# A change to a kernel

A Trainium2 kernel in raw Bass. Each change is traced through the code before it is run; then its result is given, and at the end why.

## The inputs

From the reference program:

~~~python
D_MODEL = 2048
BATCH = 1
SEQ = 512
DEPTH = 1
CHUNK = 64
HEAD_DIM = 64
EPS = 1e-6
MASK_VALUE = -1e30
A_Q_HEADS = 16
A_KV_HEADS = 4
A_GROUP = A_Q_HEADS // A_KV_HEADS
A_WINDOW = 128
A_WINDOW_CHUNKS = A_WINDOW // CHUNK
ROPE_THETA = 500000.0
ROT_DIM = HEAD_DIM // 4
B_HEADS = 16
B_LEFT_CHUNKS = 8
B_BAND = (B_LEFT_CHUNKS + 1) * CHUNK
REL_MIN = -(CHUNK - 1)
REL_MAX = 256
N_REL = REL_MAX - REL_MIN + 1
A_Q_W = A_Q_HEADS * HEAD_DIM
A_KV_W = A_KV_HEADS * HEAD_DIM
B_W = B_HEADS * HEAD_DIM
IN_W = A_Q_W + 2 * A_KV_W + 3 * B_W + 2 * D_MODEL
PEER_HEADS = 8
PEER_KEYS = 128
PEER_EXPERTS = PEER_KEYS * PEER_KEYS
PEER_QDIM = 256
PEER_HALF = PEER_QDIM // 2
PEER_TOPK = 16
TOKEN_BLOCK = 128
kernel_name = "hybrid_swa_sink_chunkrel_peer"
_drawn_inputs = setup_inputs
def setup_inputs(seed: int = 0) -> dict:
    key = jax.random.key(seed)
    ks = jax.random.split(key, 20)
    f32 = jnp.float32
    nrm = lambda k, shape, sc: jax.random.normal(k, shape, f32) * sc
    L = DEPTH
    return {
        'x': nrm(ks[0], (BATCH, SEQ, D_MODEL), 1.0),
        'norm1_gain': 1.0 + nrm(ks[1], (L, D_MODEL), 0.02),
        'w_in': nrm(ks[2], (L, D_MODEL, IN_W), D_MODEL ** -0.5),
        'b_gate': nrm(ks[3], (L, 2 * D_MODEL), 0.02),
        'q_norm_a': 1.0 + nrm(ks[4], (L, HEAD_DIM), 0.02),
        'k_norm_a': 1.0 + nrm(ks[5], (L, HEAD_DIM), 0.02),
        'attn_sinks': nrm(ks[6], (L, A_Q_HEADS), 0.5),
        'q_norm_b': 1.0 + nrm(ks[7], (L, HEAD_DIM), 0.02),
        'k_norm_b': 1.0 + nrm(ks[8], (L, HEAD_DIM), 0.02),
        'rel_bias': nrm(ks[9], (L, B_HEADS, N_REL), 0.1),
        'w_branch_a': nrm(ks[10], (L, A_Q_W, D_MODEL), A_Q_W ** -0.5),
        'w_branch_b': nrm(ks[11], (L, B_W, D_MODEL), B_W ** -0.5),
        'w_out': nrm(ks[12], (L, D_MODEL, D_MODEL), D_MODEL ** -0.5),
        'norm2_gain': 1.0 + nrm(ks[13], (L, D_MODEL), 0.02),
        'peer_w_query': nrm(ks[14], (L, D_MODEL, PEER_HEADS * PEER_QDIM), D_MODEL ** -0.5),
        'peer_sub_keys1': nrm(ks[15], (L, PEER_HEADS, PEER_KEYS, PEER_HALF), PEER_HALF ** -0.5),
        'peer_sub_keys2': nrm(ks[16], (L, PEER_HEADS, PEER_KEYS, PEER_HALF), PEER_HALF ** -0.5),
        'peer_down': nrm(ks[17], (L, PEER_EXPERTS, D_MODEL), D_MODEL ** -0.5),
        'peer_up': nrm(ks[18], (L, PEER_EXPERTS, D_MODEL), PEER_HEADS ** -0.5),
    }
def setup_inputs(seed=0):
    import zlib
    import numpy as np
    out = dict(_drawn_inputs(seed))
    spreads = {}
    factors = {'norm1_gain': 4.901,
     'b_gate': 8.0,
     'q_norm_a': 8.0,
     'k_norm_a': 7.778,
     'attn_sinks': 8.0,
     'q_norm_b': 8.0,
     'k_norm_b': 8.0,
     'rel_bias': 3.658,
     'norm2_gain': 8.0}
    for name, (base, spread) in spreads.items():
        noise = np.random.default_rng([zlib.crc32(name.encode()), seed]).standard_normal(out[name].shape)
        drawn = base * np.exp(spread * noise) if base else spread * noise
        out[name] = __import__('jax').numpy.asarray(drawn.astype(out[name].dtype))
    for name, factor in factors.items():
        out[name] = (out[name] * factor).astype(out[name].dtype)
    return out
~~~

## The kernel

This version passes the check below. Parts that the changes do not touch are left out, as marked.

~~~python
import numpy as np
import concourse.bass as bass
from concourse import mybir
from contextlib import ExitStack
D = 2048
S = 512
P = 128
CT = D // P
TT = S // P
HD = 64
EPS = 1e-6
A_PAIRS = 8
B_PAIRS = 8
A_QW, A_KVW, B_W = 1024, 256, 1024
N_GATE = 2 * CT
HEADS = 8
TOPK = 16
KEYS = 128
EXPERT_TILES = 128
GROUPS = EXPERT_TILES // 4
B_PRE = 0
B_ATT_A = 5
B_ATT_B = B_ATT_A + 4 * 7
B_EPI = B_ATT_B + 4 * 8
B_BRANCH = B_EPI + 3
B_OUT = B_BRANCH + 16
B_QUERY = B_OUT + 16
B_DOWN = B_QUERY + 16
B_UP = B_DOWN + EXPERT_TILES
N_BLOCKS = B_UP + 4 * GROUPS
DOWN_TOPK = 11
GATE_GROUPS = 16
GT = S // GATE_GROUPS
MAIN, AUX, SC, TR, YB = 0, 2, 3, 5, 7
F32, F32R, U32 = mybir.dt.float32, mybir.dt.float32r, mybir.dt.uint32
ACT = mybir.ActivationFunctionType
ALU = mybir.AluOpType
AX = mybir.AxisListType.X
C_G1, C_G2, C_BG, C_QA, C_KA, C_QB, C_KB, C_SINK, C_EPS, N_COLS = 0, 16, 32, 64, 65, 66, 67, 68, 84, 85
def need(eng, sem, value):
    if not (isinstance(value, int) and value <= 0):
        eng.wait_ge(sem, value)
def repeat(eng, n, body, first=0):
    body(first)
    if n - first == 2:
        body(first + 1)
    elif n - first > 2:
        with eng.Fori(first + 1, n) as i:
            body(i)
def build(nc, x_t, w_stream, small, keys_t, rel_ext, consts, out):
    ctx = ExitStack()
    with ctx:
        sem = lambda name: ctx.enter_context(nc.semaphore(name))
        K = 1024
        BASE = 16512
        def at(name, kb, cols, dt=F32):
            return nc.alloc_sbuf_tensor_at(name, [P, cols], dt, offset=BASE + int(kb * K))
        raw = [at(f"w_raw{s}", 8 * s, 2048) for s in range(2)]
        whi = [at(f"w_hi{s}", 16 + 8 * s, 2048, F32R) for s in range(2)]
        wlo = [at(f"w_lo{s}", 32 + 8 * s, 2048, F32R) for s in range(2)]
        cst = at("cst", 48, 6 * 128)
        ident, head_ones, rot_t, ones = (cst[:, 128 * k:128 * k + 128] for k in range(4))
        mask_a = at("mask_a", 51, 256)
        iota = at("iota", 52, 128)
        cols = at("cols", 52.5, N_COLS)
        qscaled = at("qscaled", 52.875, 2)
        xn_hi, xn_lo = at("xn_hi", 53, CT * S, F32R), at("xn_lo", 85, CT * S, F32R)
        y_hi, y_lo = at("y_hi", 53, CT * S, F32R), at("y_lo", 85, CT * S, F32R)
        h = at("h", 53, CT * S)
        s_all = at("s_all", 85, TT * 16 * KEYS)
        gate_buf = at("gate_buf", 85, KEYS * GT)
        oh2 = [at(f"oh2_{s}", 101 + 2 * s, 512, F32R) for s in range(2)]
        oh1 = at("oh1", 105, 512)
        g_oh = [at(f"g_oh_{s}", 107 + 4 * s, 1024, F32R) for s in range(2)]
        g_part = [at(f"g_part{s}", kb, 512) for s, kb in enumerate((115, 205))]
        act_hi = [at(f"act_hi{s}", 85 + 8 * s, 4 * S, F32R) for s in range(2)]
        act_lo = [at(f"act_lo{s}", 101 + 8 * s, 4 * S, F32R) for s in range(2)]
        x_raw = at("x_raw", 117, CT * S)
        y_all = at("y_all", 117, CT * S)
        mix_hi, mix_lo = at("mix_hi", 117, CT * S, F32R), at("mix_lo", 149, CT * S, F32R)
        hn_hi, hn_lo = at("hn_hi", 117, CT * S, F32R), at("hn_lo", 149, CT * S, F32R)
        q_st, k_st, q_at, k_at = (at(n, 149 + 2 * k, S) for k, n in enumerate(["q_st", "k_st", "q_at", "k_at"]))
        v_raw, v_st, v_at = (at(n, 157 + 2 * k, S) for k, n in enumerate(["v_raw", "v_st", "v_at"]))
        g_raw = [at(f"g_raw{s}", 163 + 2 * s, S) for s in range(3)]
# ... lines 85 to 88 left out
        bias = [at(f"bias{s}", 189 + 2 * s, S) for s in range(2)]
# ... lines 90 to 96 left out
        m1 = [at(f"m1_{s}", 197 + 2 * s, S) for s in range(2)]
        m2 = [at(f"m2_{s}", 201 + 2 * s, S) for s in range(2)]
        ss2, sq2, diag = (at(n, 181 + 2 * k, S) for k, n in enumerate(["ss2", "sq2", "diag"]))
        mean2, root2, newt2 = (at(n, 187 + k / 32, TT) for k, n in enumerate(["mean2", "root2", "newt2"]))
        keys = at("keys", 191, 16 * KEYS)
        q_sb = [at(f"q_sb{s}", 199 + 2 * s, S) for s in range(2)]
        hn_t = [at(f"hn_t{s}", 199 + 2 * s, S) for s in range(4)]
        gel_all = at("gel_all", 181, 4 * S)
        gel = [gel_all[:, S * s:S * (s + 1)] for s in range(4)]
        tk_in, tk_m, cand, cand_m, eq, prod = (
# ... lines 107 to 117 left out
        ps = ctx.enter_context(nc.psum_tensor("ps", [P, 8, 512], F32))
        bias_skew = nc.dram_tensor("bias_skew", [16, P * 640], F32).ap()
        gate_dram = nc.dram_tensor("gate_dram", [N_GATE, P, S], F32).ap()
        gel_dram = nc.dram_tensor("gel_dram", [GROUPS, P, 4 * S], F32).ap()
        g_dram = nc.dram_tensor("g_dram", [GATE_GROUPS, P, KEYS * GT], F32).ap()
# ... lines 123 to 127 left out
        hi_ready, lo_ready = sem("w_hi_ready"), sem("w_lo_ready")
        quarters = sem("mm_quarters")
        sq_acc, xsq, ss_mm = sem("sq_summed"), sem("x_squared"), sem("sum_over_features")
        x_log, x_guess, eps_ready = sem("x_log"), sem("x_rstd_guess"), sem("x_eps_ready")
        xhi_ready, xlo_ready = sem("x_hi_ready"), sem("x_lo_ready")
        hlo_pool = sem("hn_lo_odd_tiles")
        mean_ready, v_scaled = sem("mean_square_ready"), sem("values_scaled")
        qs_ready = sem("gains_scaled")
        tile_out = sem("tile_out")
# ... lines 137 to 146 left out
        gb_ready, sig_ready, mix_done = sem("gate_biased"), sem("gate_sigmoid"), sem("mix_done")
        xh_in, h_done, ss2_done, ss2_mm, y02 = sem("x_again"), sem("h_done"), sem("h_squares"), sem("h_sum"), sem("h_root")
        diag_ready, rstd2_mm = sem("h_rstd_diagonal"), sem("h_rstd_spread")
        hs_ready, hhi_ready, hlo_ready = sem("h_scaled"), sem("hn_hi_ready"), sem("hn_lo_ready")
        keys_in, qsb_ready, ks_mm, sall = sem("keys_in"), sem("query_sb"), sem("key_scores_mm"), sem("key_scores")
        gel_done, gel_out = sem("gelu_done"), sem("gelu_stored")
        tv_sub, tv_exp, tk_done, tk_tr = sem("top_shifted"), sem("top_exp"), sem("topk_done"), sem("topk_transposed")
# ... lines 154 to 159 left out
        def raw_count(base, j, i, per=4):
            return 16 * ((base + j) // 2 + 1) + 8 * per * i
        def skewed(head):
            return bias_skew[head, 127:127 + P * 639].rearrange("(p c) -> p c", c=639)[:, 0:512]
        @block.sync
        def _(sp):
            def load_x(k):
                sp.dma_start(x_raw[:, 2048 * k:2048 * (k + 1)], x_t[:, 2048 * k:2048 * (k + 1)]).then_inc(s_x[k], 16)
            sp.dma_start(raw[0][:, :], w_stream[0]).then_inc(raw_in[0], 16)
            load_x(0)
            load_x(1)
            load_x(2)
            sp.dma_start(raw[1][:, :], w_stream[1]).then_inc(raw_in[1], 16)
            load_x(3)
            def load(i):
                for s in range(2):
                    need(sp, hi_ready, 2 * i + s - 1)
                    need(sp, lo_ready, 2 * i + s - 1)
                    src = w_stream[2 * i + s] if isinstance(i, int) else w_stream[bass.ds(2 * i + s, 1)].rearrange("a p c -> (a p) c")
                    sp.dma_start(raw[s][:, :], src).then_inc(raw_in[s], 16)
            repeat(sp, N_BLOCKS // 2, load, 1)
            for f in range(CT):
                sp.wait_ge(acc_done, CT * (GROUPS - 1) + f + 1)
                sp.dma_start(out[:, S * f:S * (f + 1)], h[:, S * f:S * (f + 1)]).then_inc(s_out, 16)
            sp.wait_ge(s_out, 16 * CT)
        @block.gpsimd
        def _(pool):
            def split(i):
                for s in range(1 if isinstance(i, int) and i == 0 else 0, 2):
                    pool.wait_ge(hi_ready, 2 * i + s + 1)
                    nc.gpsimd.tensor_tensor(wlo[s][:, :], raw[s][:, :], whi[s][:, :].bitcast(F32),
                                            ALU.subtract).then_inc(lo_ready, 1)
            def low_odd(ring, hi_, lo_, hi_done, done):
                for c in range(1, CT, 2):
                    pool.wait_ge(hi_done, c + 1)
                    nc.gpsimd.tensor_tensor(lo_[:, S * c:S * (c + 1)], ring[c % 4][:, :],
                                            hi_[:, S * c:S * (c + 1)].bitcast(F32), ALU.subtract).then_inc(done, 1)
            pool.wait_ge(lo_ready, 1)
            split(0)
            with pool.Fori(1, B_QUERY // 2 + 1) as i:
                split(i)
            low_odd(hn_t, hn_hi, hn_lo, hhi_ready, hlo_pool)
            with pool.Fori(B_QUERY // 2 + 1, N_BLOCKS // 2) as i:
                split(i)
        @block.scalar
        def _(act):
            def hi(base, j, i=0, per=4):
                s = (base + j) % 2
                b = base + j + per * i
                act.wait_ge(raw_in[s], raw_count(base, j, i, per))
                need(act, quarters, 4 * (b - 1))
                nc.scalar.activation(whi[s][:, :], raw[s][:, :], ACT.Copy).then_inc(hi_ready, 1)
            def take(b, s, dst):
                act.wait_ge(quarters, 4 * b + 4)
                nc.scalar.activation(dst, ps[:, MAIN + s, :], ACT.Copy).then_inc(tile_out, 1)
            def square(b, src):
                act.wait_ge(tile_out, b + 1)
                nc.scalar.activation(sq[:, :], src, ACT.Square).then_inc(sq_ready, 1)
            def rsqrt_guess(t):
                act.wait_ge(mean_ready, t + 1)
                nc.scalar.activation(rst[:, :], var[:, :], ACT.Ln)
                act.drain()
                nc.scalar.activation(rst[:, :], rst[:, :], ACT.Exp, scale=-0.5).then_inc(var_ready, 1)
            def take_v(t, dst):
                act.wait_ge(vt_ready, t + 1)
                nc.scalar.activation(dst, ps[:, AUX, :], ACT.Copy).then_inc(v_sb, 1)
            def take_gate(b, s, slot, gi, stored):
                need(act, g_out[slot], 16 * stored)
                take(b, s, g_raw[slot][:, :])
                act.wait_ge(tile_out, b + 1)
                dst = gate_dram[gi] if isinstance(gi, int) else gate_dram[bass.ds(gi, 1)].rearrange("a p c -> (a p) c")
                act.dma_start(dst, g_raw[slot][:, :]).then_inc(g_out[slot], 16)
            def keys_of(kind, s):
                return min(s % 4 + 1, 2 if kind == "A" else 4)
# ... lines 234 to 250 left out
            def load_bias(head, slot):
                act.dma_start(bias[slot][:, :], skewed(head)).then_inc(bias_in[slot], 16)
# ... lines 253 to 390 left out
            def branches(i):
                act.wait_ge(ylo_ready, CT)
                need(act, mix_done, 4 * i)
                for f in range(4):
                    act.dma_start(g_in[f][:, :].rearrange("p (g t) -> p g t", g=2),
                                  gate_dram[bass.ds(8 * i + 2 * f, 2)].rearrange("g p t -> p g t")).then_inc(gin[f], 16)
                for f in range(4):
                    hi(B_BRANCH, f + 2, i)
                    act.wait_ge(gb_ready, 4 * i + f + 1)
                    nc.scalar.activation(g_in[f][:, :], g_in[f][:, :], ACT.Sigmoid).then_inc(sig_ready, 1)
            repeat(act, 4, branches)
            act.wait_ge(quarters, 4 * B_OUT)
            act.dma_start(h[:, :], x_t).then_inc(xh_in, 16)
            act.wait_ge(mix_done, 16)
            act.dma_start(keys[:, :], keys_t).then_inc(keys_in, 16)
            def project_out(i):
                for f in range(4):
                    hi(B_OUT, f + 2, i)
            repeat(act, 4, project_out)
            nc.scalar.activation(newt2[:, 0:1], cols[:, C_EPS:C_EPS + 1], ACT.Sqrt)
            act.drain()
            act.wait_ge(ss2_mm, 1)
            nc.scalar.activation(root2[:, :], ps[:, AUX, 0:TT], ACT.Sqrt, bias=cols[:, C_EPS:C_EPS + 1],
                                 scale=1.0 / D).then_inc(y02, 1)
            for c in range(CT):
                act.wait_ge(hs_ready, c + 1)
                nc.scalar.activation(hn_hi[:, S * c:S * (c + 1)], hn_t[c % 4][:, :], ACT.Copy).then_inc(hhi_ready, 1)
            def queries(i):
                for f in range(4):
                    t = 4 * i + f
                    act.wait_ge(quarters, 4 * (B_QUERY + t) + 4)
                    need(act, ks_mm, t - 1)
                    nc.scalar.activation(q_sb[f % 2][:, :], ps[:, MAIN + f % 2, :], ACT.Copy).then_inc(qsb_ready, 1)
                    hi(B_QUERY, f + 2, i)
            repeat(act, 4, queries)
            def gelus(i, extra=None):
                for e in range(4):
                    t = 4 * i + e
                    if extra:
                        extra(2 * e)
                        extra(2 * e + 1)
                    act.wait_ge(quarters, 4 * (B_DOWN + t) + 4)
                    if e == 0:
                        need(act, gel_out, 16 * i)
                    nc.scalar.activation(gel[e], ps[:, MAIN + e % 2, :], ACT.Gelu).then_inc(gel_done, 1)
                    hi(B_DOWN, e + 2, i)
                act.wait_ge(gel_done, 4 * i + 4)
                dst = gel_dram[i] if isinstance(i, int) else gel_dram[bass.ds(i, 1)].rearrange("a p c -> (a p) c")
                act.dma_start(dst, gel_all[:, :]).then_inc(gel_out, 16)
            repeat(act, DOWN_TOPK - 2, gelus)
# ... lines 441 to 443 left out
            act.wait_ge(tk_tr, 1)
            nc.scalar.activation(gt_hi[:, :].bitcast(F32R), ps[:, TR, :], ACT.Copy).then_inc(gthi_ready, 1)
            gelus(DOWN_TOPK - 1)
            def store_gates(g):
                act.wait_ge(g_sb, 8 * g + 8)
                dst = g_dram[g] if isinstance(g, int) else g_dram[bass.ds(g, 1)].rearrange("a p c -> (a p) c")
                act.dma_start(dst, gate_buf[:, :]).then_inc(g_dma, 16)
            def gelus_and_gates(i):
                g = i - DOWN_TOPK
# ... lines 453 to 466 left out
            def load_group(g, s):
                dst = gel_dram[g] if isinstance(g, int) else gel_dram[bass.ds(g, 1)].rearrange("a p c -> (a p) c")
                act.dma_start(gel_in[s][:, :], dst).then_inc(up_in[s], 16)
                act.dma_start(g_exp[s][:, :].rearrange("p (g c) -> p g c", g=GATE_GROUPS),
                              g_view[:, :, bass.ds(g, 1), :].rearrange("p g k c -> p (g k) c")).then_inc(up_in[s], 16)
            def act_high(n, s, e):
                act.wait_ge(a_mul, n + 1)
                nc.scalar.activation(act_hi[s][:, S * e:S * (e + 1)], gel_in[s][:, S * e:S * (e + 1)],
                                     ACT.Copy).then_inc(a_hi, 1)
# ... lines 476 to 503 left out
        def _(v):
            vec = nc.vector
            def newton(var_, rst_, newt_):
                vec.tensor_tensor(newt_[:, :], rst_[:, :], rst_[:, :], ALU.mult)
                v.drain()
                vec.tensor_tensor(newt_[:, :], newt_[:, :], var_[:, :], ALU.mult)
                v.drain()
                vec.tensor_scalar(newt_[:, :], newt_[:, :], -0.5, 1.5, ALU.mult, ALU.add)
                v.drain()
            def normed(t, dst, gain):
                v.wait_ge(var_ready, t + 1)
                newton(var, rst, newt)
                vec.scalar_tensor_tensor(out=dst, in0=dst, scalar=gain, in1=rst[:, :], op0=ALU.mult, op1=ALU.mult)
                v.drain()
                vec.tensor_tensor(dst, dst, newt[:, :], ALU.mult).then_inc(nrm_done, 1)
            def rope(t, src, dst):
                v.wait_ge(rot_ready, t + 1)
                vec.tensor_tensor(rope_t[:, :], ps[:, AUX, :], sin[:, :], ALU.mult)
                vec.tensor_tensor(dst, src, cos[:, :], ALU.mult)
                v.drain()
                vec.tensor_tensor(dst, dst, rope_t[:, :], ALU.add).then_inc(rope_done, 1)
# ... lines 525 to 549 left out
            def first_rstd():
                v.wait_ge(x_guess, 1)
                vec.tensor_tensor(newt[:, :], eps_x[:, :], rstd_x[:, :], ALU.mult)
                v.drain()
                vec.scalar_tensor_tensor(out=newt[:, :], in0=newt[:, :], scalar=-0.5 / EPS, in1=rstd_x[:, :],
                                         op0=ALU.mult, op1=ALU.mult)
                v.drain()
                vec.scalar_tensor_tensor(out=rstd_x[:, :], in0=newt[:, :], scalar=1.5, in1=rstd_x[:, :],
                                         op0=ALU.add, op1=ALU.mult)
                v.drain()
            def mean_square(t):
                v.wait_ge(ss_ready, t + 1)
                vec.scalar_tensor_tensor(out=var[:, :], in0=ps[:, AUX, :], scalar=1.0 / HD, in1=eps_x[:, :],
                                         op0=ALU.mult, op1=ALU.add).then_inc(mean_ready, 1)
                v.drain()
            def scale_v(n, b):
                v.wait_ge(tile_out, b + 1)
                vec.tensor_tensor(v_raw[:, :], v_raw[:, :], rstd_x[:, :], ALU.mult).then_inc(v_scaled, 1)
            def normed_tiles(src, gain, rstd, ring, hi_, lo_, scaled, hi_done, lo_done, lo_pool):
                def low(c):
                    v.wait_ge(hi_done, c + 1)
                    vec.tensor_tensor(lo_[:, S * c:S * (c + 1)], ring[c % 4][:, :],
                                      hi_[:, S * c:S * (c + 1)].bitcast(F32), ALU.subtract).then_inc(lo_done, 1)
                for c in range(CT):
                    if c >= 4 and c % 2:
                        v.wait_ge(lo_pool, c // 2 - 1)
                    elif c >= 4:
                        v.drain()
                    vec.scalar_tensor_tensor(out=ring[c % 4][:, :], in0=src[:, S * c:S * (c + 1)],
                                             scalar=cols[:, gain + c:gain + c + 1], in1=rstd,
                                             op0=ALU.mult, op1=ALU.mult).then_inc(scaled, 1)
                    if c >= 2 and c % 2 == 0:
                        low(c - 2)
                low(CT - 2)
            mean_square(0)
            normed(0, k_st[:, :], cols[:, C_KA:C_KA + 1])
            rope(0, k_st[:, :], ka[0][:, :])
# ... lines 587 to 627 left out
            def attended(a):
                v.wait_ge(s_pv, 8 * a + 8)
                vec.tensor_scalar(y_all[:, bass.ds(S * a, S)], ps[:, YB, :], 1.0, None, ALU.mult).then_inc(y_done, 1)
# ... lines 631 to 689 left out
            def branches(i):
# ... lines 691 to 701 left out
                for f in range(4):
# ... lines 703 to 705 left out
                    v.wait_ge(sig_ready, t + 1)
                    v.wait_ge(quarters, 4 * (B_BRANCH + 4 * i + 2 * (f // 2) + 1) + 2 * r + 2)
                    vec.tensor_tensor(m1[r][:, :], ps[:, bank, :], g_in[f][:, 0:S], ALU.mult)
                    vec.tensor_tensor(m2[r][:, :], ps[:, bank + 2, :], g_in[f][:, S:2 * S], ALU.mult)
# ... lines 710 to 714 left out
                    vec.tensor_tensor(mix_lo[:, bass.ds(S * t, S)], m1[r][:, :],
                                      mix_hi[:, bass.ds(S * t, S)].bitcast(F32), ALU.subtract).then_inc(mix_done, 1)
                v.drain()
            repeat(v, 4, branches)
            vec.memset(ss2[:, :], 0.0)
            v.wait_ge(xh_in, 16)
            def project_out(i):
                for f in range(4):
                    t = 4 * i + f
                    hf = h[:, bass.ds(S * t, S)]
                    v.drain()
                    v.wait_ge(quarters, 4 * (B_OUT + t) + 4)
                    vec.tensor_tensor(hf, ps[:, MAIN + f % 2, :], hf, ALU.add).then_inc(h_done, 1)
                    v.drain()
                    vec.tensor_tensor(sq2[:, :], hf, hf, ALU.mult)
                    v.drain()
                    vec.tensor_tensor(ss2[:, :], ss2[:, :], sq2[:, :], ALU.add).then_inc(ss2_done, 1)
            repeat(v, 4, project_out)
            v.wait_ge(y02, 1)
            vec.reciprocal(root2[:, :], root2[:, :])
            vec.tensor_scalar(mean2[:, :], ps[:, AUX, 0:TT], 1.0 / D, EPS, ALU.mult, ALU.add)
# ... lines 736 to 744 left out
            vec.tensor_tensor(diag[:, :].rearrange("p (i c) -> p i c", i=TT),
                              ident.rearrange("p (o c) -> p o c", o=1).to_broadcast([P, TT, P]),
                              root2[:, :].rearrange("p (i o) -> p i o", o=1).to_broadcast([P, TT, P]),
                              ALU.mult).then_inc(diag_ready, 1)
            v.wait_ge(rstd2_mm, 1)
            normed_tiles(h, C_G2, ps[:, YB, :], hn_t, hn_hi, hn_lo, hs_ready, hhi_ready, hlo_ready, hlo_pool)
            s_view = s_all[:, :].rearrange("p (i c) -> p i c", i=TT)
            def queries(i):
                for f in range(4):
                    t = 4 * i + f
                    v.wait_ge(ks_mm, t + 1)
                    vec.tensor_scalar(s_view[:, :, bass.ds(KEYS * t, KEYS)],
                                      ps[:, SC + f % 2, :].rearrange("p (i c) -> p i c", i=TT), 1.0, None,
                                      ALU.mult).then_inc(sall, 1)
            repeat(v, 4, queries)
            v.drain()
            def top16(src, spare, vals, idx):
                for s_, sp_, v_, i_ in zip(src, spare, vals, idx):
                    vec.max(v_[:, 0:8], s_)
# ... lines 764 to 774 left out
            def spread(a, n):
                return a.rearrange("p (k o) -> p k o", o=1).to_broadcast([P, TOPK, n])
            def tiled(a, n):
                return a.rearrange("p (o k) -> p o k", o=1).to_broadcast([P, n, TOPK])
# ... lines 779 to 821 left out
            def gates_out(g, q):
                v.wait_ge(gp_ready, 8 * g + q + 1)
                if q == 0:
                    need(v, g_dma, 16 * g)
                r = q % 2
                low_part = ps[:, SC + 2 * r:SC + 2 * r + 2, :].rearrange("p b (t h k) -> p h (b t) k", t=2, h=2)[:, 1]
                vec.tensor_tensor(gate_buf[:, :].rearrange("p (k t) -> p t k", t=GT)[:, 4 * q:4 * q + 4, :],
                                  low_part, quad(g_part[r]), ALU.add).then_inc(g_sb, 1)
# ... lines 830 to 848 left out
            def product(n, s, e):
                vec.tensor_tensor(gel_in[s][:, S * e:S * (e + 1)].rearrange("p (g t) -> p g t", g=GATE_GROUPS),
                                  gel_in[s][:, S * e:S * (e + 1)].rearrange("p (g t) -> p g t", g=GATE_GROUPS),
                                  g_exp[s][:, :].rearrange("p (g k t) -> p g k t", k=4, t=GT)[:, :, e, :],
                                  ALU.mult).then_inc(a_mul, 1)
            def low(n, s, e):
                v.wait_ge(a_hi, n + 1)
                vec.tensor_tensor(act_lo[s][:, S * e:S * (e + 1)], gel_in[s][:, S * e:S * (e + 1)],
                                  act_hi[s][:, S * e:S * (e + 1)].bitcast(F32), ALU.subtract).then_inc(a_lo, 1)
# ... lines 858 to 883 left out
        def _(pe):
            mm = nc.tensor.matmul
            def stream(b, s, tiles, extras=None, before=None):
                pe.wait_ge(lo_ready, b + 1)
                extras = extras or {}
                n = 0
                per = 16 // len(tiles)
                for k, (bank, free, rhs) in enumerate(tiles):
                    if free:
                        need(pe, *free)
                    for c in range(per):
                        if before and k == 0:
                            pe.wait_ge(*before(c))
                        w = slice(P * (per * k + c), P * (per * k + c + 1))
                        hi_, lo_ = rhs[c]
                        for lhs, r in ((whi[s], hi_), (whi[s], lo_), (wlo[s], hi_)):
                            m = mm(ps[:, bank, :], lhs[:, w], r, start=(n % (3 * per) == 0),
                                   stop=(n % (3 * per) == 3 * per - 1))
                            n += 1
                            if n % 12 == 0:
                                m.then_inc(quarters, 1)
                            for work in extras.get(n, ()):
                                work()
            def operand(hi_t, lo_t, c0=0, n=CT):
                return [(hi_t[:, S * c:S * (c + 1)], lo_t[:, S * c:S * (c + 1)]) for c in range(c0, c0 + n)]
            def sum_heads(t, waits=()):
                for w in waits:
                    need(pe, *w)
                pe.wait_ge(sq_ready, t + 1)
                mm(ps[:, AUX, :], head_ones, sq[:, :], start=True, stop=True).then_inc(ss_ready, 1)
            def rotate(t, norm, src):
                pe.wait_ge(nrm_done, norm + 1)
                mm(ps[:, AUX, :], rot_t, src, start=True, stop=True).then_inc(rot_ready, 1)
            def turn_v(t, waits=()):
                for w in waits:
                    need(pe, *w)
                pe.wait_ge(v_scaled, t + 1)
                for i in range(TT):
                    m = nc.tensor.transpose(ps[:, AUX, P * i:P * (i + 1)], v_raw[:, P * i:P * (i + 1)], ident)
                m.then_inc(vt_ready, 1)
            xn = operand(xn_hi, xn_lo)
            def proj(b, s, extras=None, before=None):
                stream(b, s, [(MAIN + s, (tile_out, b - 1), xn)], extras, before)
            def sum_features():
                pe.wait_ge(sq_acc, CT)
                mm(ps[:, AUX, :], ones, sq[:, :], start=True, stop=True).then_inc(ss_mm, 1)
            halves = lambda even, odd: lambda c: ((even, odd)[c % 2], c // 2 + 1)
            proj(0, 0, before=lambda c: (xlo_ready, c + 1))
            pe.wait_ge(s_const, 80)
            proj(1, 1, {30: [sum_features]})
# ... lines 934 to 939 left out
                def where(u):
                    hf, i = u // 4, u % 4
                    return hf, i, range(max(0, i - 1) if kind == "A" else 0, i + 1)
# ... lines 943 to 969 left out
            def with_steps(kind, G, a, blocks, extra, first, gap):
                plan = [dict() for _ in blocks]
                todo = [(first + gap * k, (lambda k=k: step(kind, G, k, a))) for k in range(10)] + list(extra)
                for pos, work in todo:
                    j = min((pos - 1) // 48, len(blocks) - 1)
                    plan[j].setdefault(pos - 48 * j, []).append(work)
                for (b, s), extras in zip(blocks, plan):
                    proj(b, s, extras)
            def pair_a(i, n0, G, more=()):
                n, a = n0 + i, n0 - 1 + i
                b = B_ATT_A + 4 * (n0 - 1) + 4 * i
                with_steps("A", G, a, [(b + j, (1 + j) % 2) for j in range(4)],
                           [(76, lambda: sum_heads(2 + n, [(v_sb, 2), (rope_done, 2 + n)])),
                            (130, lambda: rotate(2 + n, 2 + n, q_st[:, :])), *more], 12, 18)
# ... lines 984 to 988 left out
            def pair_b(i, n0, kind):
                n, a = n0 + i, n0 - 1 + i
                b = B_ATT_B + 4 * (n0 - 8) + 4 * i
                t = 10 + 2 * (n - 8)
                free = [(rope_done, 10)] if kind == "A" else [(v_sb, 2 + n - 8)]
                with_steps(kind, 1, a, [(b + j, (1 + j) % 2) for j in range(4)],
                           [(76, lambda: sum_heads(t, free)),
                            (124, lambda: sum_heads(t + 1, [(var_ready, t + 1)])),
                            (168, lambda: turn_v(2 + n - 8, [(var_ready, t + 2)]))], 12, 18)
# ... lines 998 to 1002 left out
            def branches(i):
                for jj in range(2):
                    for side, rhs in enumerate((ya, yb)):
                        stream(B_BRANCH + 4 * i + 2 * jj + side, side,
                               [(4 * jj + 2 * side + ff, (mix_done, 4 * i + 2 * jj - 2), rhs) for ff in range(2)],
                               before=(lambda c, side=side: (ylo_ready, 1 + 8 * side + c)) if jj == 0 else None)
            repeat(pe, 4, branches)
            mixed = operand(mix_hi, mix_lo)
            def project_out(i):
                pe.wait_ge(mix_done, CT - 2)
                for f in range(4):
                    t = 4 * i + f
                    stream(B_OUT + t, f % 2, [(MAIN + f % 2, (h_done, t - 1), mixed)],
                           before=(lambda c: (mix_done, c + 1)) if f == 0 else None)
            repeat(pe, 4, project_out)
            pe.wait_ge(ss2_done, CT)
            for i in range(TT):
                m = mm(ps[:, AUX, i:i + 1], ss2[:, P * i:P * (i + 1)], ones[:, 0:1], start=True, stop=True)
            m.then_inc(ss2_mm, 1)
            pe.wait_ge(diag_ready, 1)
            mm(ps[:, YB, :], ones, diag[:, :], start=True, stop=True).then_inc(rstd2_mm, 1)
            hn = operand(hn_hi, hn_lo)
            pe.wait_ge(keys_in, 16)
            def key_scores(t, r):
                pe.wait_ge(qsb_ready, t + 1)
                need(pe, sall, t - 1)
                for i in range(TT):
                    m = mm(ps[:, SC + r, P * i:P * (i + 1)], q_sb[r][:, P * i:P * (i + 1)],
                           keys[:, bass.ds(KEYS * t, KEYS)], start=True, stop=True)
                m.then_inc(ks_mm, 1)
            def queries(i):
                for f in range(4):
                    t = 4 * i + f
                    before = halves(hlo_ready, hlo_pool) if f == 0 else None
                    last = {} if isinstance(t, int) and t == 0 else {24: [lambda t=t, f=f: key_scores(t - 1, (f + 1) % 2)]}
                    stream(B_QUERY + t, f % 2, [(MAIN + f % 2, (qsb_ready, t - 1), hn)], last, before)
            repeat(pe, 4, queries)
            pe.wait_ge(qsb_ready, CT)
            key_scores(CT - 1, 1)
            def down(i, gates=None):
                for e in range(4):
                    t = 4 * i + e
                    extras = {}
                    if gates:
                        extras = {12: [lambda e=e: gates(2 * e)], 36: [lambda e=e: gates(2 * e + 1)]}
                    stream(B_DOWN + t, e % 2, [(MAIN + e % 2, (gel_done, t - 1), hn)], extras)
            repeat(pe, DOWN_TOPK - 1, down)
            pe.wait_ge(tk_done, 1)
            for bank, src in ((TR, tv_all), (TR + 1, i1_all), (YB, i2_all)):
# ... lines 1052 to 1057 left out
                def gates(q):
                    n, r = 8 * g + q, q % 2
                    pe.wait_ge(oh_ready, n + 1)
                    need(pe, g_sb, n - 1)
                    for t in range(4):
                        both = slice(2 * KEYS * (t % 2), 2 * KEYS * (t % 2 + 1))
                        m = mm(ps[:, SC + 2 * r + t // 2, both], oh2[r][:, KEYS * t:KEYS * (t + 1)],
                               g_oh[r][:, 2 * KEYS * t:2 * KEYS * (t + 1)], start=True, stop=True)
                    m.then_inc(g_mm, 1)
# ... lines 1067 to 1070 left out
            def up(i):
                for gg in range(2):
                    g = 2 * i + gg
                    rhs = operand(act_hi[gg], act_lo[gg], 0, 4)
                    pe.wait_ge(a_lo, 4 * g + 4)
                    for q in range(4):
                        if q == 1:
                            pe.wait_ge(gel_done, EXPERT_TILES)
                        stream(B_UP + 4 * g + q, q % 2,
                               [((4 * q + d + 2) % 8, (acc_done, CT * g + 4 * q + d - 7), rhs) for d in range(4)])
            repeat(pe, GROUPS // 2, up)
_INS = ["x_t", "w_stream", "small", "keys_t", "rel_ext", "consts"]
# ... lines 1083 to 1108 left out
    def tiles(m):
        return m.reshape(CT, P, -1, P).transpose(2, 1, 0, 3).reshape(-1, P, 2048)
# ... lines 1111 to 1114 left out
    kb, vb, ga, gb = qb + 8, qb + 16, qb + 24, qb + 24 + CT
# ... lines 1116 to 1122 left out
    for b, src in enumerate(order):
# ... lines 1124 to 1145 left out
def kernel(**inputs):
    import concourse.bacc as bacc
    from concourse.bass_utils import run_bass_kernel_spmd
    arrays = lay_out({k: np.asarray(v) for k, v in inputs.items()})
    nc = bacc.Bacc("TRN2", target_bir_lowering=False, num_devices=1)
    args = [nc.dram_tensor(n, arrays[n].shape, F32, kind="ExternalInput").ap() for n in _INS]
    out = nc.dram_tensor("out", (P, CT * S), F32, kind="ExternalOutput").ap()
    build(nc, *args, out)
    got = run_bass_kernel_spmd(nc, [arrays], core_ids=[0]).results[0]["out"]
    return np.ascontiguousarray(got.reshape(P, CT, S).transpose(2, 1, 0).reshape(1, S, D))
~~~

## The check

Each version is built for the chip and then run in the instruction-level simulator with its race detector on. The run must end, and the outputs must be finite and agree with the reference within bounds. A version can fail by a data race, a semaphore race, a deadlock, NaN or inf, wrong values, a read of memory that it has not written, or a refusal by the build. The simulator fills memory that was never written with NaN and refuses most reads of bytes that still belong to an earlier tile.

## Change 1, to the kernel above

~~~diff
--- before.py
+++ after.py
@@ -58,7 +58,7 @@
         raw = [at(f"w_raw{s}", 8 * s, 2048) for s in range(2)]
         whi = [at(f"w_hi{s}", 16 + 8 * s, 2048, F32R) for s in range(2)]
         wlo = [at(f"w_lo{s}", 32 + 8 * s, 2048, F32R) for s in range(2)]
-        cst = at("cst", 48, 6 * 128)
+        cst = at("cst", 48, 4 * 128)
         ident, head_ones, rot_t, ones = (cst[:, 128 * k:128 * k + 128] for k in range(4))
         mask_a = at("mask_a", 51, 256)
         iota = at("iota", 52, 128)
@@ -67,18 +67,18 @@
         xn_hi, xn_lo = at("xn_hi", 53, CT * S, F32R), at("xn_lo", 85, CT * S, F32R)
         y_hi, y_lo = at("y_hi", 53, CT * S, F32R), at("y_lo", 85, CT * S, F32R)
         h = at("h", 53, CT * S)
-        s_all = at("s_all", 85, TT * 16 * KEYS)
-        gate_buf = at("gate_buf", 85, KEYS * GT)
-        oh2 = [at(f"oh2_{s}", 101 + 2 * s, 512, F32R) for s in range(2)]
-        oh1 = at("oh1", 105, 512)
-        g_oh = [at(f"g_oh_{s}", 107 + 4 * s, 1024, F32R) for s in range(2)]
-        g_part = [at(f"g_part{s}", kb, 512) for s, kb in enumerate((115, 205))]
-        act_hi = [at(f"act_hi{s}", 85 + 8 * s, 4 * S, F32R) for s in range(2)]
-        act_lo = [at(f"act_lo{s}", 101 + 8 * s, 4 * S, F32R) for s in range(2)]
+        s_all = at("s_all", 149, TT * 16 * KEYS)
+        gate_buf = at("gate_buf", 149, KEYS * GT)
+        oh2 = [at(f"oh2_{s}", 165 + 2 * s, 512, F32R) for s in range(2)]
+        oh1 = at("oh1", 169, 512)
+        g_oh = [at(f"g_oh_{s}", 171 + 4 * s, 1024, F32R) for s in range(2)]
+        g_part = [at(f"g_part{s}", kb, 512) for s, kb in enumerate((179, 205))]
+        act_hi = [at(f"act_hi{s}", 149 + 8 * s, 4 * S, F32R) for s in range(2)]
+        act_lo = [at(f"act_lo{s}", 165 + 8 * s, 4 * S, F32R) for s in range(2)]
         x_raw = at("x_raw", 117, CT * S)
         y_all = at("y_all", 117, CT * S)
         mix_hi, mix_lo = at("mix_hi", 117, CT * S, F32R), at("mix_lo", 149, CT * S, F32R)
-        hn_hi, hn_lo = at("hn_hi", 117, CT * S, F32R), at("hn_lo", 149, CT * S, F32R)
+        hn_hi, hn_lo = at("hn_hi", 85, CT * S, F32R), at("hn_lo", 117, CT * S, F32R)
         q_st, k_st, q_at, k_at = (at(n, 149 + 2 * k, S) for k, n in enumerate(["q_st", "k_st", "q_at", "k_at"]))
         v_raw, v_st, v_at = (at(n, 157 + 2 * k, S) for k, n in enumerate(["v_raw", "v_st", "v_at"]))
         g_raw = [at(f"g_raw{s}", 163 + 2 * s, S) for s in range(3)]
@@ -100,7 +100,7 @@
         mean2, root2, newt2 = (at(n, 187 + k / 32, TT) for k, n in enumerate(["mean2", "root2", "newt2"]))
         keys = at("keys", 191, 16 * KEYS)
         q_sb = [at(f"q_sb{s}", 199 + 2 * s, S) for s in range(2)]
-        hn_t = [at(f"hn_t{s}", 199 + 2 * s, S) for s in range(4)]
+        rstd_h = at("rstd_h", 50, S)
         gel_all = at("gel_all", 181, 4 * S)
         gel = [gel_all[:, S * s:S * (s + 1)] for s in range(4)]
         tk_in, tk_m, cand, cand_m, eq, prod = (
@@ -130,7 +130,6 @@
         sq_acc, xsq, ss_mm = sem("sq_summed"), sem("x_squared"), sem("sum_over_features")
         x_log, x_guess, eps_ready = sem("x_log"), sem("x_rstd_guess"), sem("x_eps_ready")
         xhi_ready, xlo_ready = sem("x_hi_ready"), sem("x_lo_ready")
-        hlo_pool = sem("hn_lo_odd_tiles")
         mean_ready, v_scaled = sem("mean_square_ready"), sem("values_scaled")
         qs_ready = sem("gains_scaled")
         tile_out = sem("tile_out")
@@ -147,7 +146,8 @@
         gb_ready, sig_ready, mix_done = sem("gate_biased"), sem("gate_sigmoid"), sem("mix_done")
         xh_in, h_done, ss2_done, ss2_mm, y02 = sem("x_again"), sem("h_done"), sem("h_squares"), sem("h_sum"), sem("h_root")
         diag_ready, rstd2_mm = sem("h_rstd_diagonal"), sem("h_rstd_spread")
-        hs_ready, hhi_ready, hlo_ready = sem("h_scaled"), sem("hn_hi_ready"), sem("hn_lo_ready")
+        hhi_ready, hlo_ready, rstd_h_ready = sem("h_hi_ready"), sem("h_lo_ready"), sem("h_rstd_ready")
+        down_out, pre_ready = sem("down_out_of_psum"), sem("down_scaled")
         keys_in, qsb_ready, ks_mm, sall = sem("keys_in"), sem("query_sb"), sem("key_scores_mm"), sem("key_scores")
         gel_done, gel_out = sem("gelu_done"), sem("gelu_stored")
         tv_sub, tv_exp, tk_done, tk_tr = sem("top_shifted"), sem("top_exp"), sem("topk_done"), sem("topk_transposed")
@@ -189,17 +189,25 @@
                     pool.wait_ge(hi_ready, 2 * i + s + 1)
                     nc.gpsimd.tensor_tensor(wlo[s][:, :], raw[s][:, :], whi[s][:, :].bitcast(F32),
                                             ALU.subtract).then_inc(lo_ready, 1)
-            def low_odd(ring, hi_, lo_, hi_done, done):
-                for c in range(1, CT, 2):
-                    pool.wait_ge(hi_done, c + 1)
-                    nc.gpsimd.tensor_tensor(lo_[:, S * c:S * (c + 1)], ring[c % 4][:, :],
-                                            hi_[:, S * c:S * (c + 1)].bitcast(F32), ALU.subtract).then_inc(done, 1)
+            def low(b, s):
+                pool.wait_ge(hi_ready, b + 1)
+                nc.gpsimd.tensor_tensor(wlo[s][:, :], raw[s][:, :], whi[s][:, :].bitcast(F32),
+                                        ALU.subtract).then_inc(lo_ready, 1)
+            def scale_down(i):
+                for e in range(4):
+                    t = 4 * i + e
+                    low(B_DOWN + t + 1, (e + 1) % 2)
+                    pool.wait_ge(down_out, t + 1)
+                    nc.gpsimd.tensor_tensor(gel[e], gel[e], rstd_h[:, :], ALU.mult).then_inc(pre_ready, 1)
             pool.wait_ge(lo_ready, 1)
             split(0)
-            with pool.Fori(1, B_QUERY // 2 + 1) as i:
+            with pool.Fori(1, B_DOWN // 2) as i:
                 split(i)
-            low_odd(hn_t, hn_hi, hn_lo, hhi_ready, hlo_pool)
-            with pool.Fori(B_QUERY // 2 + 1, N_BLOCKS // 2) as i:
+            low(B_DOWN, 0)
+            pool.wait_ge(rstd_h_ready, 1)
+            repeat(pool, GROUPS, scale_down)
+            low(B_UP + 1, 1)
+            with pool.Fori(B_UP // 2 + 1, N_BLOCKS // 2) as i:
                 split(i)
         @block.scalar
         def _(act):
@@ -403,18 +411,11 @@
             act.dma_start(h[:, :], x_t).then_inc(xh_in, 16)
             act.wait_ge(mix_done, 16)
             act.dma_start(keys[:, :], keys_t).then_inc(keys_in, 16)
-            def project_out(i):
-                for f in range(4):
-                    hi(B_OUT, f + 2, i)
-            repeat(act, 4, project_out)
-            nc.scalar.activation(newt2[:, 0:1], cols[:, C_EPS:C_EPS + 1], ACT.Sqrt)
-            act.drain()
-            act.wait_ge(ss2_mm, 1)
-            nc.scalar.activation(root2[:, :], ps[:, AUX, 0:TT], ACT.Sqrt, bias=cols[:, C_EPS:C_EPS + 1],
-                                 scale=1.0 / D).then_inc(y02, 1)
-            for c in range(CT):
-                act.wait_ge(hs_ready, c + 1)
-                nc.scalar.activation(hn_hi[:, S * c:S * (c + 1)], hn_t[c % 4][:, :], ACT.Copy).then_inc(hhi_ready, 1)
+            for t in range(CT):
+                hi(B_OUT, t + 2)
+                act.wait_ge(h_done, t + 1)
+                nc.scalar.activation(hn_hi[:, S * t:S * (t + 1)], h[:, S * t:S * (t + 1)], ACT.Identity,
+                                     scale=cols[:, C_G2 + t:C_G2 + t + 1]).then_inc(hhi_ready, 1)
             def queries(i):
                 for f in range(4):
                     t = 4 * i + f
@@ -422,6 +423,10 @@
                     need(act, ks_mm, t - 1)
                     nc.scalar.activation(q_sb[f % 2][:, :], ps[:, MAIN + f % 2, :], ACT.Copy).then_inc(qsb_ready, 1)
                     hi(B_QUERY, f + 2, i)
+                    if isinstance(t, int) and t == 0:
+                        act.wait_ge(ss2_mm, 1)
+                        nc.scalar.activation(root2[:, :], ps[:, AUX, 0:TT], ACT.Sqrt, bias=cols[:, C_EPS:C_EPS + 1],
+                                             scale=1.0 / D).then_inc(y02, 1)
             repeat(act, 4, queries)
             def gelus(i, extra=None):
                 for e in range(4):
@@ -432,8 +437,10 @@
                     act.wait_ge(quarters, 4 * (B_DOWN + t) + 4)
                     if e == 0:
                         need(act, gel_out, 16 * i)
-                    nc.scalar.activation(gel[e], ps[:, MAIN + e % 2, :], ACT.Gelu).then_inc(gel_done, 1)
+                    nc.scalar.activation(gel[e], ps[:, MAIN + e % 2, :], ACT.Copy).then_inc(down_out, 1)
                     hi(B_DOWN, e + 2, i)
+                    act.wait_ge(pre_ready, t + 1)
+                    nc.scalar.activation(gel[e], gel[e], ACT.Gelu).then_inc(gel_done, 1)
                 act.wait_ge(gel_done, 4 * i + 4)
                 dst = gel_dram[i] if isinstance(i, int) else gel_dram[bass.ds(i, 1)].rearrange("a p c -> (a p) c")
                 act.dma_start(dst, gel_all[:, :]).then_inc(gel_out, 16)
@@ -565,22 +572,6 @@
             def scale_v(n, b):
                 v.wait_ge(tile_out, b + 1)
                 vec.tensor_tensor(v_raw[:, :], v_raw[:, :], rstd_x[:, :], ALU.mult).then_inc(v_scaled, 1)
-            def normed_tiles(src, gain, rstd, ring, hi_, lo_, scaled, hi_done, lo_done, lo_pool):
-                def low(c):
-                    v.wait_ge(hi_done, c + 1)
-                    vec.tensor_tensor(lo_[:, S * c:S * (c + 1)], ring[c % 4][:, :],
-                                      hi_[:, S * c:S * (c + 1)].bitcast(F32), ALU.subtract).then_inc(lo_done, 1)
-                for c in range(CT):
-                    if c >= 4 and c % 2:
-                        v.wait_ge(lo_pool, c // 2 - 1)
-                    elif c >= 4:
-                        v.drain()
-                    vec.scalar_tensor_tensor(out=ring[c % 4][:, :], in0=src[:, S * c:S * (c + 1)],
-                                             scalar=cols[:, gain + c:gain + c + 1], in1=rstd,
-                                             op0=ALU.mult, op1=ALU.mult).then_inc(scaled, 1)
-                    if c >= 2 and c % 2 == 0:
-                        low(c - 2)
-                low(CT - 2)
             mean_square(0)
             normed(0, k_st[:, :], cols[:, C_KA:C_KA + 1])
             rope(0, k_st[:, :], ka[0][:, :])
@@ -718,18 +709,37 @@
             repeat(v, 4, branches)
             vec.memset(ss2[:, :], 0.0)
             v.wait_ge(xh_in, 16)
-            def project_out(i):
+            def residual(t, f):
+                v.wait_ge(quarters, 4 * (B_OUT + t) + 4)
+                hf = h[:, bass.ds(S * t, S)]
+                vec.tensor_tensor(hf, ps[:, MAIN + f % 2, :], hf, ALU.add).then_inc(h_done, 1)
+                v.drain()
+            def add_square(t):
+                hf = h[:, bass.ds(S * t, S)]
+                vec.tensor_tensor(sq2[:, :], hf, hf, ALU.mult)
+                v.drain()
+                vec.tensor_tensor(ss2[:, :], ss2[:, :], sq2[:, :], ALU.add).then_inc(ss2_done, 1)
+                v.drain()
+            def low_h(c):
+                v.wait_ge(hhi_ready, c + 1)
+                vec.scalar_tensor_tensor(out=hn_lo[:, S * c:S * (c + 1)], in0=h[:, S * c:S * (c + 1)],
+                                         scalar=cols[:, C_G2 + c:C_G2 + c + 1],
+                                         in1=hn_hi[:, S * c:S * (c + 1)].bitcast(F32),
+                                         op0=ALU.mult, op1=ALU.subtract).then_inc(hlo_ready, 1)
+            v.drain()
+            with v.Fori(0, 3) as i:
                 for f in range(4):
-                    t = 4 * i + f
-                    hf = h[:, bass.ds(S * t, S)]
-                    v.drain()
-                    v.wait_ge(quarters, 4 * (B_OUT + t) + 4)
-                    vec.tensor_tensor(hf, ps[:, MAIN + f % 2, :], hf, ALU.add).then_inc(h_done, 1)
-                    v.drain()
-                    vec.tensor_tensor(sq2[:, :], hf, hf, ALU.mult)
-                    v.drain()
-                    vec.tensor_tensor(ss2[:, :], ss2[:, :], sq2[:, :], ALU.add).then_inc(ss2_done, 1)
-            repeat(v, 4, project_out)
+                    residual(4 * i + f, f)
+                    add_square(4 * i + f)
+            for t in range(12, CT - 1):
+                residual(t, t % 4)
+                add_square(t)
+            v.wait_ge(quarters, 4 * B_QUERY)
+            low_h(0)
+            residual(CT - 1, 3)
+            for c in range(1, CT):
+                low_h(c)
+            add_square(CT - 1)
             v.wait_ge(y02, 1)
             vec.reciprocal(root2[:, :], root2[:, :])
             vec.tensor_scalar(mean2[:, :], ps[:, AUX, 0:TT], 1.0 / D, EPS, ALU.mult, ALU.add)
@@ -747,14 +757,15 @@
                               root2[:, :].rearrange("p (i o) -> p i o", o=1).to_broadcast([P, TT, P]),
                               ALU.mult).then_inc(diag_ready, 1)
             v.wait_ge(rstd2_mm, 1)
-            normed_tiles(h, C_G2, ps[:, YB, :], hn_t, hn_hi, hn_lo, hs_ready, hhi_ready, hlo_ready, hlo_pool)
+            vec.tensor_scalar(rstd_h[:, :], ps[:, YB, :], 1.0, None, ALU.mult).then_inc(rstd_h_ready, 1)
             s_view = s_all[:, :].rearrange("p (i c) -> p i c", i=TT)
             def queries(i):
                 for f in range(4):
                     t = 4 * i + f
                     v.wait_ge(ks_mm, t + 1)
-                    vec.tensor_scalar(s_view[:, :, bass.ds(KEYS * t, KEYS)],
-                                      ps[:, SC + f % 2, :].rearrange("p (i c) -> p i c", i=TT), 1.0, None,
+                    vec.tensor_tensor(s_view[:, :, bass.ds(KEYS * t, KEYS)],
+                                      ps[:, SC + f % 2, :].rearrange("p (i c) -> p i c", i=TT),
+                                      root2[:, :].rearrange("p (i o) -> p i o", o=1).to_broadcast([P, TT, KEYS]),
                                       ALU.mult).then_inc(sall, 1)
             repeat(v, 4, queries)
             v.drain()
@@ -927,7 +938,6 @@
             def sum_features():
                 pe.wait_ge(sq_acc, CT)
                 mm(ps[:, AUX, :], ones, sq[:, :], start=True, stop=True).then_inc(ss_mm, 1)
-            halves = lambda even, odd: lambda c: ((even, odd)[c % 2], c // 2 + 1)
             proj(0, 0, before=lambda c: (xlo_ready, c + 1))
             pe.wait_ge(s_const, 80)
             proj(1, 1, {30: [sum_features]})
@@ -1015,12 +1025,14 @@
                     stream(B_OUT + t, f % 2, [(MAIN + f % 2, (h_done, t - 1), mixed)],
                            before=(lambda c: (mix_done, c + 1)) if f == 0 else None)
             repeat(pe, 4, project_out)
-            pe.wait_ge(ss2_done, CT)
-            for i in range(TT):
-                m = mm(ps[:, AUX, i:i + 1], ss2[:, P * i:P * (i + 1)], ones[:, 0:1], start=True, stop=True)
-            m.then_inc(ss2_mm, 1)
-            pe.wait_ge(diag_ready, 1)
-            mm(ps[:, YB, :], ones, diag[:, :], start=True, stop=True).then_inc(rstd2_mm, 1)
+            def sum_h():
+                pe.wait_ge(ss2_done, CT)
+                for i in range(TT):
+                    m = mm(ps[:, AUX, i:i + 1], ss2[:, P * i:P * (i + 1)], ones[:, 0:1], start=True, stop=True)
+                m.then_inc(ss2_mm, 1)
+            def spread_rstd():
+                pe.wait_ge(diag_ready, 1)
+                mm(ps[:, YB, :], ones, diag[:, :], start=True, stop=True).then_inc(rstd2_mm, 1)
             hn = operand(hn_hi, hn_lo)
             pe.wait_ge(keys_in, 16)
             def key_scores(t, r):
@@ -1033,8 +1045,10 @@
             def queries(i):
                 for f in range(4):
                     t = 4 * i + f
-                    before = halves(hlo_ready, hlo_pool) if f == 0 else None
+                    before = (lambda c: (hlo_ready, c + 1)) if isinstance(t, int) and t == 0 else None
                     last = {} if isinstance(t, int) and t == 0 else {24: [lambda t=t, f=f: key_scores(t - 1, (f + 1) % 2)]}
+                    if isinstance(t, int) and t == 1:
+                        last = {12: [sum_h], 24: last[24], 40: [spread_rstd]}
                     stream(B_QUERY + t, f % 2, [(MAIN + f % 2, (qsb_ready, t - 1), hn)], last, before)
             repeat(pe, 4, queries)
             pe.wait_ge(qsb_ready, CT)
@@ -1045,7 +1059,7 @@
                     extras = {}
                     if gates:
                         extras = {12: [lambda e=e: gates(2 * e)], 36: [lambda e=e: gates(2 * e + 1)]}
-                    stream(B_DOWN + t, e % 2, [(MAIN + e % 2, (gel_done, t - 1), hn)], extras)
+                    stream(B_DOWN + t, e % 2, [(MAIN + e % 2, (down_out, t - 1), hn)], extras)
             repeat(pe, DOWN_TOPK - 1, down)
             pe.wait_ge(tk_done, 1)
             for bank, src in ((TR, tv_all), (TR + 1, i1_all), (YB, i2_all)):
@@ -1075,7 +1089,7 @@
                     pe.wait_ge(a_lo, 4 * g + 4)
                     for q in range(4):
                         if q == 1:
-                            pe.wait_ge(gel_done, EXPERT_TILES)
+                            pe.wait_ge(down_out, EXPERT_TILES)
                         stream(B_UP + 4 * g + q, q % 2,
                                [((4 * q + d + 2) % 8, (acc_done, CT * g + 4 * q + d - 7), rhs) for d in range(4)])
             repeat(pe, GROUPS // 2, up)
~~~

### Trace

1. The hunks, in order.
   - `cst` shrinks to 4*128 columns, so it covers 48 to 50 KiB.
   - `s_all`, `gate_buf`, `oh2`, `oh1`, `g_oh`, `g_part[0]`, `act_hi` and `act_lo` move up 64 KiB, into 149 to 181. `hn_hi` moves to 85 and `hn_lo` to 117.
   - Ring `hn_t` goes. `rstd_h` arrives at 50, 2 KiB.
   - `hlo_pool` and `hs_ready` go. `rstd_h_ready`, `down_out` and `pre_ready` arrive.
   - Pool: `low`, `scale_down`, and new loop bounds.
   - ACT: the project-out loop now writes `hn_hi`. The Sqrt moves after query tile 0. The down copy, pool scale and Gelu become three steps on `gel[e]`.
   - Vector: `residual`, `add_square`, `low_h` and the copy to `rstd_h`. The query scores are multiplied by `root2`.
   - PE: `sum_h` and `spread_rstd` run inside query block 1. The MAIN banks in the down phase are freed by `down_out`, as is the wait in `up`.

2. Space at 48 to 52 KiB. `rstd_h` covers 50 to 52 and shares 51 to 52 with `mask_a`. The mask belongs to attention, and `rstd_h` is written after `rstd2_mm`, long after the branches. The visible `cst` slices use columns 0 to 511 only. The DMA that fills `cst` is in omitted lines, so its width cannot be read here.

3. Does `hn_hi` at 85 land on live data? It shares bytes with `y_lo`, read by the branch matmuls. ACT writes tile t after `act.wait_ge(h_done, t + 1)`, which follows block B_OUT+t, and matmuls complete in program order. `hn_lo` at 117 shares bytes with `mix_hi`. `v.wait_ge(quarters, 4 * B_QUERY)` stands before `low_h(0)`, so block B_OUT+15 has finished. Both moves are ordered.

4. MAIN banks at the B_OUT to B_QUERY boundary. Query block 0 overwrites bank 0, last read by `residual(14)`, and waits `hlo_ready` 1. `low_h(0)` comes after `residual(14)` and its drain. Block 1 overwrites bank 1, read by `residual(15)`. Block 0 already waited `hlo_ready` 16, and `low_h(1)` comes after `residual(15)` with its drain.

5. Can the new statistics path lock up? PE block B_QUERY+1 at n=12 waits `ss2_done` 16, supplied by `add_square(15)`, which needs only vector work and `hhi_ready` 16. ACT, after t=0, waits `ss2_mm` 1 and raises `y02`. Vector then builds `diag`, and PE at n=40 waits `diag_ready`. At n=24 `key_scores(0, 0)` needs `qsb_ready` 1, given before the Sqrt. The weights of that block come from `hi(B_OUT, 17)`, already issued. No cycle.

6. Pool counts. B_DOWN = 5+28+32+3+16+16+16 = 116 and B_UP = 244. `Fori(1, 58)` covers blocks 2 to 115, then `low(116, 0)`. `scale_down` covers 117 at t=0, 181 at t=64 and 244 at t=127, with slots 1, 1 and 0, all matching parity. `low(245, 1)` and the loop from 123 continue at 246. Each block appears once. For t=0, `low(117)` needs `hi_ready` 118, from the last query tile's `hi(B_QUERY, 17)`. The next down block's weights therefore do not depend on the pending `down_out`.

7. Chain on `gel[e]`. ACT copies and raises `down_out`. Pool waits `down_out` t+1, multiplies and raises `pre_ready`. ACT waits `pre_ready` t+1 before Gelu, then `gel_done`, then the store. Reuse waits `gel_out` 16*i. The three accesses are ordered, and GpSimd touches SBUF only.

8. The new read of `root2`. Its address is 187 KiB + 32 bytes, 16 bytes long. `gel_all` starts at 181 KiB and is 8 KiB long, so `gel[3]` is 187 to 189 KiB and covers `root2`. Before the change the last visible read of `root2` was the one that raised `diag_ready`, which PE waits for. Now all sixteen vector query instructions read it, up to the one raising `sall` to 16.

9. What orders those reads before ACT writes `gel[3]` at t=3? ACT waits `quarters` 4*(B_DOWN+3)+4 = 480, so the question passes to PE. PE's last use of `sall` is in `key_scores(15, 1)`: `need(pe, sall, t - 1)` asks for 14. That covers vector tiles 0 to 13. Tiles 14 and 15 are not covered. PE then runs `down` for i=0, whose waits are `lo_ready` and `down_out`, with no extras. `tk_done` is waited only after ten groups.

10. Could another engine close it? ACT's `hi` waits `raw_in` and `quarters`. SP waits `hi_ready` and `lo_ready`. Pool waits `rstd_h_ready`, raised before the vector query loop, then `hi_ready` and `down_out`. ACT's own `need(act, ks_mm, t - 1)` asks for 14 at most, behind which PE had waited only for `sall` 12, so it does not reach tiles 14 and 15. The first `gelus` has `gel_out` 0 and so no wait. The omitted ACT lines 441 to 443 come after `repeat(act, DOWN_TOPK - 2, gelus)`, too late for the first group. The overlap between tiles 14 and 15 reading `root2` and ACT writing `gel[3]` stays unordered. In practice vector is probably several blocks ahead, but that is timing and no wait. The Trainium skill's architecture page says engines run in parallel and synchronize only through semaphores.

11. Remaining places. AUX is written by `sum_h`, read by ACT, then by vector after `y02`, with no later printed writer close by. YB is copied after `rstd2_mm`. `up` frees banks 0 and 1 with `down_out` 128, ACT's last read of them. Scaling is consistent: queries are linear in the hidden state, and the scores get `root2` per token. Down gets `rstd_h` before Gelu. `s_all` at 149 is written after `ks_mm`, past the last read of `mix_lo`.

12. Weighing. The numerical path and the waits for deadlock hold. The one fault found is in step 9: `root2` lives under `gel[3]`, its lifetime was stretched to the end of the queries, and no wait joins `sall` 15 and 16 to ACT's write. A detector that goes by ordering should report this write-after-read. The unseen `cst` load is a lesser risk. The forecast is a data race.

Verdict before the run: it fails with a data race (chance of passing: 14 in 100).

### Result

The version failed with a data race.

~~~text
RaceCondition: Single-core race (core 0)
WRITE(gel_all_140) without proper synchronization with prior op READ(root2_134) which is DVE instruction #1236, but this WRITE is only synchronized with DVE instructions through #1234.
Prior Instruction I-3621 : DVE TensorTensor out=[dt.float32@s_all_65_set:R[DVE_tmp_3626][[8192, 128], [2048, 4], [1, 128]]] in=[dt.float32@ps_set+2048:[[4096, 128], [1, 512]], dt.float32@root2_134_set:[[4, 128], [1, 4], [0, 128]]] op=AluOpType.mult  update:S[key_scores]++1
Current Instruction I-1491 : ACT Activation wait:S[mm_quarters]>=480 out=[dt.float32@gel_all_140_set+1536:[[2048, 128], [1, 512]]] in=[dt.float32@ps_set+512:[[4096, 128], [1, 512]], 0, 1, 0] func=ActivationFunctionType.Copy  update:S[down_out_of_psum]++1
~~~

## Trying a fix

Step 9 found it. The DVE TensorTensor raising `key_scores` reads `root2` at 187 KiB + 32 bytes; the ACT copy waiting `mm_quarters` 480 writes `gel[3]`, 187 to 189 KiB. DVE #1236 lies beyond the ordered #1234. ACT needs `sall` 16 before its down phase.

~~~diff
--- before.py
+++ after.py
@@ -429,4 +429,5 @@
                                              scale=1.0 / D).then_inc(y02, 1)
             repeat(act, 4, queries)
+            act.wait_ge(sall, CT)
             def gelus(i, extra=None):
                 for e in range(4):
~~~

`sall` reaches 16 only after the last read of `root2`, so every ACT write to `gel[3]` follows it. No cycle arises: the sixteen key scores need `qsb_ready` 16 and weights up to block B_QUERY+15, all supplied before the new wait. No space or count changes. The remaining risk is a later fault hidden by this one, in the moved buffers or left-out waits on `gel_done`; the printed lines show none. Chance of passing: 81 in 100.

The patched version passed the check.

The run confirms that no race is left that the check sees, and that the new wait causes no deadlock; the patched version was not run on a chip. It cures the fault and keeps the whole change. The wait also holds ACT's copies into `gel[0]` to `gel[2]`, which do not touch `root2`, so it orders a little more than the fault needs. A place for `root2` outside `gel_all`, free until the last scores are written, would not need this wait.

## Why change 1 failed

The deciding rule is in the message and the code: bytes may be overwritten only by an access that is ordered after their last read; between two engines, as here, by a wait or by a chain of waits. The Trainium skill's architecture page calls unsynced access to the same memory a real hazard. Before the change the last printed read of `root2` raised `diag_ready`, and PE waited for it ahead of the query blocks. On a chip the write comes four blocks of 48 matmuls after the last scores, so harm is possible but unlikely.

The trace in hindsight. Steps 8 and 9 decided it: the address overlap, then `sall` 14 against 16 reads. Recounted: B_DOWN 116, B_UP 244, `Fori(1, 58)` over blocks 2 to 115, and `hi_ready` 118 for block 117 all hold. The doubt of step 2 about the omitted load of `cst` is settled for the simulator, since the patched version passes with the 512-column `cst` and `rstd_h` at 50. Likewise the statistics path of step 5 and the Pool chain of steps 6 and 7 ran to the end there. Step 10 rested on the place of left-out ACT lines 441 to 443, after nine groups, which is printed.

To carry over. When a change adds later reads of a small buffer, list every tile whose byte range covers it and check that the next writer's wait chain reaches the last new read; a ring wait of `t - 1` leaves the last two tiles uncovered.
